# A change to a kernel

A Trainium2 kernel in Tile. Each change is traced through the code before it is run; then its result is given, and at the end why.

## The inputs

From the reference program:

~~~python
D_MODEL = 1024
BATCH = 1
SEQ = 256
DEPTH = 2
GRID_W = 64
CTX_LEN = 256
HEAD_DIM = 64
DIFF_HEADS = 4
DIFF_V_DIM = 2 * HEAD_DIM
WIN_Q_HEADS = 8
WIN_KV_HEADS = 2
WINDOW = 128
WIN_BLOCK = 128
Q_BLOCK = 128
ROPE_BASE = 10000.0
DIFF_QK_W = DIFF_HEADS * 2 * HEAD_DIM
DIFF_VW = DIFF_HEADS * DIFF_V_DIM
WIN_Q_W = WIN_Q_HEADS * HEAD_DIM
WIN_KV_W = WIN_KV_HEADS * HEAD_DIM
Q_W = DIFF_QK_W + WIN_Q_W
KV_W = DIFF_QK_W + DIFF_VW + 2 * WIN_KV_W
ATTN_PROJ_W = Q_W + KV_W
MIX_W = DIFF_VW + WIN_Q_W
HYENA_ORDER = 2
SHORT_CONV = 3
FILTER_EMB = 33
FILTER_HID = 64
FILTER_OUT_SCALE = 0.05
DECAY_TARGET = 1e-2
FAST_DECAY_PCT = 0.3
SLOW_DECAY_PCT = 1.5
N_EXPERTS = 16
N_GROUPS = 4
EXPERTS_PER_GROUP = N_EXPERTS // N_GROUPS
TOP_K = 2
EXPERT_FF = 1024
MOE_BLOCK = 128
LN_EPS = 1e-5
DEEPNORM_ALPHA = (2 * DEPTH) ** 0.25
DEEPNORM_BETA = (8 * DEPTH) ** -0.25
NEG_INF = -1e30
kernel_name = 'hybrid_diffattn_wingqa_hyena_groupmoe'
~~~

The reference program's inputs, by name, type and shape:

~~~text
x: float32 [1, 256, 1024]
c: float32 [1, 1024]
ctx: float32 [1, 256, 1024]
c_ctx: float32 [1024]
mod_w: float32 [2, 1024, 6144]
mod_b: float32 [2, 6144]
ln_g: float32 [2, 2, 1024]
ln_b: float32 [2, 2, 1024]
attn_w_in: float32 [1, 1024, 2304]
attn_lambda: float32 [1, 4, 64]
attn_subln_g: float32 [1, 128]
attn_sink: float32 [1, 8]
attn_w_out: float32 [1, 1024, 1024]
hy_w_in: float32 [1, 1024, 3072]
hy_conv_w: float32 [1, 3, 3072]
hy_conv_b: float32 [1, 3072]
hy_ffn_w_in: float32 [1, 33, 64]
hy_ffn_w_hid: float32 [1, 2, 64, 64]
hy_ffn_b: float32 [1, 3, 64]
hy_sin_freq: float32 [1, 3, 64]
hy_ffn_w_out: float32 [1, 64, 4096]
hy_skip: float32 [1, 2, 1024]
hy_w_out: float32 [1, 1024, 1024]
router_w: float32 [1024, 16]
router_bias: float32 [16]
exp_w_gate: float32 [2, 16, 1024, 1024]
exp_w_up: float32 [2, 16, 1024, 1024]
exp_w_down: float32 [2, 16, 1024, 1024]
~~~

## The kernel

This version passes the check below. Parts that the changes do not touch are left out, as marked.

~~~python
import math
from contextlib import ExitStack
import concourse.bass as bass
import concourse.tile as tile
from concourse import mybir
F32 = mybir.dt.float32
F32R = mybir.dt.float32r
BF16 = mybir.dt.bfloat16
I32 = mybir.dt.int32
AF = mybir.ActivationFunctionType
ALU = mybir.AluOpType
AX = mybir.AxisListType
ET = mybir.EngineType
PSUM = bass.MemoryType.PSUM
DRAM = bass.MemoryType.DRAM
N, D, NE, FF = 256, 1024, 16, 1024
KC = D // 128
ALPHA = 4 ** 0.25
EPS = 1e-5
LAM_INIT = 0.8 - 0.6 * math.exp(0.0)
NEG = -1e30
BIG = 1e30
PAD = -3e38
RING = 12
MORE = [4, 5]
DENSE = 2
ORDER = [2, 3, 4, 5, 6, 7, 8, 9, 10, 11, 12, 13]
# ... lines 28 to 39 stand in the diff
IOTAS = [32, 64]
MAGIC = 12582912.0
C_HI = 6.28125
C_LO = 2 * math.pi - 6.28125
PI_F = 3.1415925
OI = 0
OIO = 128
OKEY = OIO + 128 * len(IOTAS)
OI16 = OKEY + 16
OCAP = OI16 + 16
BKEEP = OCAP + 16
# ... lines 51 to 54 left out
def emit(tc, I, O):
# ... lines 56 to 58 left out
    with es:
        cp = es.enter_context(tc.tile_pool(name="cp", bufs=1))
# ... lines 61 to 66 left out
        def abank(i=None):
            if i is None:
                i = bturn[0]
                bturn[0] = (i + 1) % 6
            return accp.tile([128, 512], F32, name=f"acc{i}", tag=f"acc{i}")
# ... lines 72 to 77 left out
        slots = {"turn": RING - 1, "more": 0}
# ... lines 79 to 98 left out
        def load(src, shape, slot=None):
# ... lines 100 to 134 left out
        xs = cp.tile([128, 2, D], F32, name="xs")
        rw = cp.tile([128, KC, NE], F32, name="rw")
        rb = cp.tile([128, NE], F32, name="rb")
# ... lines 138 to 150 left out
        def setup(ip):
# ... lines 152 to 155 left out
            act.dma_start(out=xs, in_=I["x"].rearrange("o (t p) d -> p (o t) d", p=128))
# ... lines 157 to 174 left out
            pool.dma_start(out=rb, in_=I["router_bias"][None, :].to_broadcast([128, NE]))
# ... lines 176 to 204 left out
        def mod_vec(l, v):
# ... lines 206 to 220 left out
            def done():
                if v % 2 == 0:
                    sums[l] = abank()
# ... lines 224 to 231 left out
        def mod_fin(l, s, bank):
            mr = md.tile([128, 512], F32, name="mr", tag="mr")
            evac(mr, bank, "v")
# ... lines 235 to 254 left out
        def mod_first():
            for h in range(2):
                bank = abank()
                for i in range(4):
# ... lines 259 to 262 left out
                    for k in range(2):
                        for v in range(2):
                            j = 2 * k + v
                            pe.matmul(bank[32 * j:32 * j + 32, :], cz[:, 2 * i + k, :], w[:, k, v], start=(i == 0), stop=(i == 3),
                                      tile_position=(0, 32 * j))
                mr = md.tile([128, 512], F32, name="mr", tag="mr")
                evac(mr, bank, "v")
# ... lines 270 to 287 left out
        def ln_stats(r, e=0):
            st = sm.tile([128, 2, 6], F32, name="st")
            for hf in range(2):
                dve.bn_stats(st[:, hf, :], r[:, 512 * hf:512 * hf + 512])
# ... lines 292 to 298 left out
        def ln_core(r, xn, e=0, halves=1):
            mv, rs = ln_stats(r, e)
            w_ = D // halves
            for h in range(halves):
                s_ = slice(w_ * h, w_ * h + w_)
                dve.tensor_scalar(out=xn[:, s_], in0=r[:, s_], scalar1=mv[:, 0:1], scalar2=rs, op0=ALU.subtract, op1=ALU.mult)
        def transpose_affine(dstT, xn, sc, sh, t, bank=mbank):
            for c0 in range(0, KC, 4):
                tb = bank()
# ... lines 308 to 316 left out
            return a_.ins, d_.ins
# ... lines 318 to 325 left out
        def stage_h2():
            return hp.tile([128, 2, D], F32, name="h2", tag="h2")
        def mixer_tail(l, stage, mixT, wout, R):
            g1b = mod_bc(stage, l, 0, "g1b", sp)
            early = expert_loads(l, 0, most=MORE[l], new=True)
# ... lines 331 to 333 left out
            h2 = stage_h2()
            lg = abank()
            rws = stage.tile([128, KC, 32], F32, name="rws", tag="rws")
            dve.memset(rws, 0.0)
            dve.tensor_tensor(out=rws[:, :, 0:16], in0=rw, in1=ca[:, :, None].to_broadcast([128, KC, NE]), op=ALU.mult)
# ... lines 339 to 343 left out
            def project(t, banks, kh):
                for kc, hf in kh:
                    m = pe.matmul(banks[hf], mixT[:, kc, 128 * t:128 * t + 128], wout[kc // 2][:, kc % 2, 512 * hf:512 * hf + 512],
                                  start=(kc == 0), stop=(kc == KC - 1))
                return m.ins
            def normalize(t, banks):
                r = rr_[t]
                for hf in range(2):
                    s_ = slice(512 * hf, 512 * hf + 512)
                    dve.tensor_tensor(out=r[:, s_], in0=banks[hf], in1=g1b[:, s_], op=ALU.mult)
                    dve.scalar_tensor_tensor(out=r[:, s_], in0=xs[:, t, s_], scalar=ALPHA, in1=r[:, s_],
                                             op0=ALU.mult, op1=ALU.add)
                ln_core(r, h2[:, t, :], halves=2)
            def logits(t, engs):
                for c0 in range(0, KC, 4):
                    tb = mbank()
                    for dc in range(c0, c0 + 4):
                        pe.transpose(tb[:, 128 * (dc - c0):128 * (dc - c0) + 128], h2[:, t, 128 * dc:128 * dc + 128], ident)
# ... lines 362 to 370 left out
            prj = [[abank(), abank()] for _ in range(2)]
            project(0, prj[0], [(kc, hf) for kc in range(KC) for hf in range(2)])
            normalize(0, prj[0])
            m = project(1, prj[1], [(kc, hf) for hf in range(2) for kc in range(KC)])
            with tc.issue_after(m):
# ... lines 376 to 380 left out
            first = expert_loads(l, 0, have=early)
# ... lines 382 to 391 left out
            R["h2T"] = xnT
# ... lines 393 to 434 left out
            ws = rp.tile([128, 2], F32, name="r_ws", tag="r_ws", bufs=1)
            dve.scalar_tensor_tensor(out=R["sort"][:, 0], in0=rk[:, 32:48], scalar=16.0, in1=keyc, op0=ALU.mult, op1=ALU.add)
            dve.tensor_tensor(out=R["rank"], in0=rk[:, 0:32].rearrange("p (t e) -> p t e", t=2), in1=off, op=ALU.add)
            def weights():
                for t in range(2):
                    dve.scalar_tensor_tensor(out=sc[:, t, :], in0=e_[:, t, :], scalar=rsum[:, t:t + 1], in1=M[:, t, :], op0=ALU.mult, op1=ALU.mult)
                dve.tensor_reduce(out=ws, in_=sc, axis=AX.X, op=ALU.add)
                dve.reciprocal(ws, ws)
                dve.tensor_tensor(out=R["wt"], in0=sc, in1=ws[:, :, None].to_broadcast([128, 2, 16]), op=ALU.mult)
            def permute(mp):
                key, key2, srt = (R["sort"][:, i] for i in range(3))
# ... lines 446 to 448 left out
                ki = R["ints"][:, 2]
                dve.tensor_copy(ki, srt)
                dve.tensor_scalar(out=R["ints"][:, 0], in0=ki, scalar1=4, scalar2=511, op0=ALU.arith_shift_right, op1=ALU.bitwise_and)
                dve.tensor_scalar(out=R["ints"][:, 1], in0=ki, scalar1=15, scalar2=15, op0=ALU.bitwise_and, op1=ALU.bitwise_xor)
                dve.tensor_copy(key, R["ints"][:, 0])
                dve.tensor_tensor(out=key2, in0=key, in1=capc, op=ALU.is_gt)
                dve.tensor_reduce(out=key[:, 0:1], in_=key2, axis=AX.X, op=ALU.max)
                dve.tensor_copy(R["ints"][:, 3], key2)
                dve.tensor_copy(R["ints"][:, 2], key)
                dve.tensor_scalar(out=key2, in0=R["ints"][:, 0], scalar1=key[:, 0:1], scalar2=None, op0=ALU.add)
                dve.tensor_copy(R["ints"][:, 4], key2)
                big, Q = (mp.tile([128, 512], F32, name="s_B", tag=f"{t_}", bufs=1)[:, :n_] for t_, n_ in (("ac", 512), ("yb", 256)))
                big = big.rearrange("p (a b c) -> p a b c", a=2, b=16)
                Q = Q.rearrange("p (b c) -> p b c", b=16)
                num = mp.tile([128, 16], F32, name="s_num", tag="s_num", bufs=1)
                dve.tensor_copy(num, R["ints"][:, 1])
                dve.tensor_tensor(out=Q, in0=num[:, :, None].to_broadcast([128, 16, 16]), in1=i16[:, None, :].to_broadcast([128, 16, 16]),
                                  op=ALU.is_equal)
                for nm in ("rank", "wt"):
                    dve.tensor_tensor(out=big, in0=R[nm][:, :, None, :].to_broadcast([128, 2, 16, 16]),
                                      in1=Q[:, None].to_broadcast([128, 2, 16, 16]), op=ALU.mult)
                    dve.tensor_reduce(out=R[nm + "P"], in_=big, axis=AX.X, op=ALU.add)
            R["permute"], R["weights"] = permute, weights
            return h2, first
        def expert_of(l, nm, idx):
            return I[nm][l, idx] if isinstance(idx, int) else I[nm][l, bass.ds(idx, 1)].rearrange("o k f -> (o k) f")
        def expert_loads(l, idx, have=(), most=12, new=False):
            def src(nm, i):
                return expert_of(l, nm, idx)[256 * i:256 * i + 256, :].rearrange("(k p) f -> p k f", p=128)
            order = [(nm, i) for i in range(4) for nm in ("exp_w_gate", "exp_w_up")] + [("exp_w_down", i) for i in range(4)]
            ts = list(have)
            for nm, i in order[len(ts):]:
                ts.append(load(src(nm, i), [2, 1024], slot=len(ts) if new else None))
                if len(ts) == most:
                    break
            return ts
        class Expert:
            def __init__(self, mp, S, tab, h2, mod, g2):
                self.S, self.G, self.nn, self.mp, self.tab, self.h2, self.g2 = S, 128 // S, D * S // 128, mp, tab, h2, g2
                self.nb, self.mod = self.nn // 128, mod
                self.bank, self.mis = [abank(i) for i in range(6)], [mbank(i) for i in range(2)]
            def t(self, shape, name, bufs=1):
                return self.mp.tile(shape, F32, name=name, tag=name, bufs=bufs)
            def pick(self, between=None):
                S, nn = self.S, self.nn
                rank, wt = self.tab
                Pu, self.Pw = self.t([128, 2, 64], "Pu"), self.t([128, 2, 128], "Pw", 2)
                for t in range(2):
                    dve.tensor_scalar(out=Pu[:, t, 0:S], in0=iot[S][:, 0:S], scalar1=rank[:, t], scalar2=None, op0=ALU.is_equal)
                if between:
                    between()
                gb = self.mis[0]
                for t in range(2):
                    for j in range(self.G):
                        pe.matmul(gb[S * j:S * j + S, 0:nn], Pu[:, t, 0:S], self.h2[:, t, nn * j:nn * j + nn],
                                  start=(t == 0), stop=(t == 1), tile_position=(0, S * j))
                for t in range(2):
                    dve.tensor_scalar(out=self.Pw[:, t, :], in0=iot[S], scalar1=rank[:, t], scalar2=wt[:, t],
                                      op0=ALU.is_equal, op1=ALU.mult)
                self.xg = self.t([128, 512], "xg")
                evac(self.xg[:, 0:nn], gb[:, 0:nn], "a")
            def turn_in(self):
                S, nn, nb = self.S, self.nn, self.nb
                tb = self.mis[1]
                for b in range(nb):
                    pe.transpose(tb[:, 128 * b:128 * b + 128], self.xg[:, 128 * b:128 * b + 128], ident)
                self.xe = self.t([128, 512], "xe")[:, 0:KC * S].rearrange("p (k s) -> p k s", s=S)
                v = self.xe.rearrange("p (j b) s -> p b j s", b=nb)
                sc, sh = (m.rearrange("p (j b) -> p b j", b=nb)[:, :, :, None].to_broadcast([128, nb, self.G, S]) for m in self.mod)
                dve.tensor_tensor(out=v, in0=tb[:, 0:nn].rearrange("p (b j s) -> p b j s", b=nb, s=S), in1=sc, op=ALU.mult)
                return dve.tensor_tensor(out=v, in0=v, in1=sh, op=ALU.add).ins
            def weights_in(self):
                tb = self.mis[0]
                for t in range(2):
                    pe.transpose(tb[:, 128 * t:128 * t + 128], self.Pw[:, t, :], ident)
                self.PT = self.t([128, N], "PT", 2)
                evac(self.PT, tb[:, 0:N], "v")
            def up(self):
                S, nn, A = self.S, self.nn, self.bank[0:2]
                for kc in range(KC):
                    for m in range(2):
                        w = self.w[kc // 2 * 2 + m][:, kc % 2, :]
                        for j in range(self.G):
                            pe.matmul(A[m][S * j:S * j + S, 0:nn], self.xe[:, kc, :], w[:, nn * j:nn * j + nn],
                                      tile_position=(0, S * j), start=(kc == 0), stop=(kc == KC - 1))
                self.ac = self.t([128, 512], "ac")[:, 0:nn]
                act.activation(self.ac, A[0][:, 0:nn], AF.Silu)
                dve.tensor_tensor(out=self.ac, in0=self.ac, in1=A[1][:, 0:nn], op=ALU.mult)
            def turn_mid(self):
                nb, tb = self.nb, self.bank[0]
                for b in range(nb):
                    pe.transpose(tb[:, 128 * b:128 * b + 128], self.ac[:, 128 * b:128 * b + 128], ident)
                self.aT = self.t([128, 4, 128], "aT")
                evac(self.aT[:, 0:nb], tb[:, 0:self.nn].rearrange("p (a b) -> p a b", b=128), "a")
            def down(self):
                S, G, nn, nb, y = self.S, self.G, self.nn, self.nb, self.bank[2]
                for kc in range(KC):
                    w = self.w[8 + kc // 2][:, kc % 2, :]
                    lhs = self.aT[:, kc % nb, S * (kc // nb):S * (kc // nb) + S]
                    for q in range(G):
                        pe.matmul(y[S * q:S * q + S, 0:nn], lhs, w[:, nn * q:nn * q + nn], tile_position=(0, S * q),
                                  start=(kc == 0), stop=(kc == KC - 1))
                self.yb = self.t([128, 512], "yb")
                g2b, g2r = self.g2
                if S == 32:
                    dve.tensor_tensor(out=self.yb[:, 0:nn], in0=y[:, 0:nn], in1=g2r, op=ALU.mult)
                else:
                    for q in range(G):
                        r = slice(S * q, S * q + S)
                        dve.tensor_tensor(out=self.yb[r, 0:nn], in0=y[r, 0:nn], in1=g2b[r, nn * q:nn * q + nn], op=ALU.mult)
            def back(self):
                S, G, nn = self.S, self.G, self.nn
                ob = [self.bank[i] for i in (4, 5, 3, 2)]
                for t in range(2):
                    for q in range(G):
                        r = slice(S * q, S * q + S)
                        o = ob[q][:, nn * t:nn * t + nn] if S == 32 else ob[2 * t + q]
                        pe.matmul(o, self.PT[r, 128 * t:128 * t + 128], self.yb[r, 0:nn], start=True, stop=True, tile_position=(S * q, 0))
                for q in range(4):
                    if S == 32:
                        x_, o = xs[:, :, nn * q:nn * q + nn], ob[q].rearrange("p (t n) -> p t n", t=2)
                    else:
                        x_, o = xs[:, q // 2, nn * (q % 2):nn * (q % 2) + nn], ob[q]
                    dve.tensor_tensor(out=x_, in0=x_, in1=o, op=ALU.add)
        def dense_loads(l, ix, half, down):
            if down:
                w = expert_of(l, "exp_w_down", ix)
                return [load(w[512 * half + 256 * i:512 * half + 256 * i + 256, :].rearrange("(k p) f -> p k f", p=128), [2, 1024]) for i in range(2)]
            ws = [expert_of(l, nm, ix) for nm in ("exp_w_gate", "exp_w_up")]
            return [[load(w[512 * i:512 * i + 512, 512 * half:512 * half + 512].rearrange("(k p) f -> p k f", p=128), [4, 512]) for i in range(2)]
                    for w in ws]
        def dense_up(mp, bank, ws, h2T):
            hid = mp.tile([128, 4, N], F32, name="hid", tag="hid", bufs=1)
            for fb in range(4):
                b = bank[4 + fb % 2]
                for m in range(2):
                    for kc in range(KC):
                        pe.matmul(b[:, N * m:N * m + N], ws[m][kc // 4][:, kc % 4, 128 * fb:128 * fb + 128], h2T[:, kc, :],
                                  start=(kc == 0), stop=(kc == KC - 1))
                act.activation(hid[:, fb, :], b[:, 0:N], AF.Silu)
                dve.tensor_tensor(out=hid[:, fb, :], in0=hid[:, fb, :], in1=b[:, N:2 * N], op=ALU.mult)
            return hid
        def dense_down(mp, bank, ws, hid, wt, g2b):
            for hf in range(2):
                s_ = slice(512 * hf, 512 * hf + 512)
                for t in range(2):
                    b = bank[4 + t]
                    for fb in range(4):
                        pe.matmul(b, hid[:, fb, 128 * t:128 * t + 128], ws[fb // 2][:, fb % 2, s_], start=(fb == 0), stop=(fb == 3))
                    o = mp.tile([128, 512], F32, name="do", tag="do", bufs=2)
                    dve.scalar_tensor_tensor(out=o, in0=b, scalar=wt[:, t], in1=g2b[:, s_], op0=ALU.mult, op1=ALU.mult)
                    dve.tensor_tensor(out=xs[:, t, s_], in0=xs[:, t, s_], in1=o, op=ALU.add)
        ENG = [ET.PE, ET.Activation, ET.DVE, ET.Pool, ET.SP]
        def moe(l, h2, R, first, filler):
            with tc.tile_pool(name=f"mp{l}", bufs=2, reuse_waits="tile") as mp:
                g2b = mod_bc(mp, l, 1, "g2b", pool)
                g2r = mp.tile([128, 256], F32, name="g2r", tag="g2r", bufs=1)
                for q in range(4):
                    pool.dma_start(out=g2r[32 * q:32 * q + 32, :], in_=mdram[l, 1].rearrange("a b -> (a b)")[None, 256 * q:256 * q + 256].to_broadcast([32, 256]))
                h2T, ints = R["h2T"], R["ints"]
                def place(p):
                    return p if p < 2 else ORDER[p - 2] + 2
                def expert(p):
                    i = place(p)
                    tab = (R["rank"][:, :, 0:1], R["wt"][:, :, 0:1]) if p == 0 else (R["rankP"][:, :, i:i + 1], R["wtP"][:, :, i:i + 1])
                    return Expert(mp, SLOTS[i], tab, h2, (fold[:, l, 0], fold[:, l, 1]), (g2b, g2r))
                def number(row, i, engines, top):
                    return nc.values_load(ints[0:1, row, i:i + 1], engines=engines, min_val=0, max_val=top)
                lng = row_bc(mp, I["ln_g"][l, 0:1, :], "hid", pool)
                lnb = [mp.tile([128, 512], F32, name="do", tag="do", bufs=2) for _ in range(2)]
                for hf in range(2):
                    pool.dma_start(out=lnb[hf], in_=I["ln_b"][l, 0:1, 512 * hf:512 * hf + 512].to_broadcast([128, 512]))
                E = expert(0)
                E.pick(R["weights"])
# ... lines 623 to 665 stand in the diff
                        E.w = expert_loads(l, number(1, place(p), [ET.SP], NE - 1))
                        E.pick()
                        E.turn_in()
                        E.up()
                        E.weights_in()
                        E.turn_mid()
                        E.down()
                        E.back()
                        if p + 1 < NPOS:
                            rare(p + 1)
                        else:
                            with tc.If(number(2, 0, ENG, 1) > 0):
                                beyond()
                def beyond():
                    cap = mp.tile([128, 16], F32, name="cap", tag="cap", bufs=1)
                    dve.tensor_copy(cap, capc)
                    bank = [abank(i) for i in range(6)]
                    with tc.For_i(0, NE):
                        with tc.If(number(3, 0, ENG, 1) > 0):
                            ix = number(1, 0, [ET.SP], NE - 1)
                            wl = mp.tile([128, 2, 1], F32, name="wl", tag="wl", bufs=1)
                            for t in range(2):
                                dve.scalar_tensor_tensor(out=wl[:, t, :], in0=R["rankP"][:, t, 0:1], scalar=cap[:, 0:1], in1=R["wtP"][:, t, 0:1],
                                                         op0=ALU.is_ge, op1=ALU.mult)
                            for half in range(2):
                                hd = dense_up(mp, bank, dense_loads(l, ix, half, 0), h2T)
                                dense_down(mp, bank, dense_loads(l, ix, half, 1), hd, wl, g2b)
                        mv_ = mp.tile([128, 6, 16], F32, name="mv_", tag="mv_", bufs=1)
                        ni = mp.tile([128, 5, 16], I32, name="ni", tag="ni", bufs=1)
                        dve.tensor_copy(ni, ints)
                        dve.tensor_copy(ints[:, :, 0:15], ni[:, :, 1:16])
                        for i, nm in enumerate(("rankP", "wtP")):
                            dve.tensor_copy(mv_[:, 2 * i:2 * i + 2], R[nm])
# ... lines 699 to 705 stand in the diff
                        ln_core(xs[:, t, :], xs[:, t, :], 1)
        hp = es.enter_context(tc.tile_pool(name="hp", bufs=1))
        def hm(shape, nm):
            return hp.tile(shape, F32, name=nm, tag="h2")
        rp = es.enter_context(tc.tile_pool(name="rp", bufs=1))
        def routing_tables():
            r = {nm: rp.tile([128, 2, 16], F32, name=nm, tag=nm, bufs=2) for nm in ("rank", "wt", "rankP", "wtP")}
            r["sort"] = rp.tile([128, 3, 16], F32, name="sort", tag="sort")
            r["ints"] = rp.tile([128, 5, 16], I32, name="ints", tag="ints", bufs=2)
            return r
        R = routing_tables()
        mixT = hm([128, KC, N], "mixT")
        with tc.tile_pool(name="s0", bufs=1) as s0:
# ... lines 719 to 725 left out
            for dc in range(KC):
                tb = mbank()
                for t in range(4):
                    src = xs[:, t, :] if t < 2 else ctx3[:, t - 2, :]
# ... lines 730 to 732 left out
            for h in mod_first():
                dcs = slice(4 * h, 4 * h + 4)
# ... lines 735 to 747 left out
            def tmp(nm="tmp"):
# ... lines 749 to 760 left out
            def proj(c0, width, toks, fin):
                st = {}
                def piece(t):
# ... lines 764 to 768 left out
                    bank = abank()
                    for kc in range(KC):
                        pe.matmul(bank[:, 0:width], hT[:, kc, 128 * t:128 * t + 128], st["w"][kc // per][:, kc % per, :],
                                  start=(kc == 0), stop=(kc == KC - 1))
                    fin(t, bank)
                return [lambda t=t: piece(t) for t in toks]
            def fin_ka(t, bank):
                o = tmp()
                if t < 2:
                    do_rope(o.rearrange("p (h g d) -> p h g d", d=64, g=2), bank.rearrange("p (h g d) -> p h g d", d=64, g=2), t, 8)
                else:
                    evac(o, bank, "a")
# ... lines 781 to 784 left out
            def fin_q(dst, pair):
                def fin(t, bank):
                    o = s0.tile([128, 4, 3, 64], F32, name="zq", tag="zq")
                    pool.memset(o[:, :, 1, :], 0.0)
                    do_rope(o[:, :, 0::2, :], pair(bank), t, 8)
                    for half in range(2):
                        tb = mbank()
                        for b in range(4):
                            src = o[:, b].rearrange("p c d -> p (c d)")[:, 64 * half:64 * half + 128]
                            pe.transpose(tb[:, 128 * b:128 * b + 128], src, ident)
                        evac(dst(half)[:, :, 128 * t:128 * t + 128], tb.rearrange("p (a b) -> p a b", a=4), "a")
# ... lines 796 to 798 left out
            def fin_va(t, bank):
                evac(va[:, t, :], bank, "a")
            def fin_kw(t, bank):
                o = tmp()[:, 0:128]
                v4 = lambda x_: x_.rearrange("p (a g d) -> p a g d", g=2, d=64)
                if t < 2:
                    do_rope(v4(o), v4(bank[:, 0:128]), t, 2)
                else:
                    evac(o, bank[:, 0:128], "a")
# ... lines 808 to 810 left out
                evac(vw[:, t, :], bank[:, 128:256], "a")
# ... lines 812 to 819 left out
            def diff_scores(h, qc):
                mx = sm.tile([128, 2], F32, name="mx")
                sums = sm.tile([128, 2], F32, name="sums")
                bk = [abank(), abank()]
# ... lines 824 to 844 left out
            def win_scores(hp_, qc):
# ... lines 846 to 848 left out
                bk = [abank(), abank()]
# ... lines 850 to 893 left out
            kb = [abank() for _ in range(4)]
# ... lines 895 to 943 left out
        if True:
            wo = out_weights(I["attn_w_out"][0])
            rmore = more_ring(0)
            with tc.tile_pool(name="s0b", bufs=1, reuse_waits="tile") as s0b:
                h2, first = mixer_tail(0, s0b, mixT, wo, R)
# ... lines 949 to 951 left out
        def filt_mlp():
# ... lines 953 to 966 left out
            hid = zT
            kdim = 33
            for a in range(3):
                b = mbank()
                w = hfi if a == 0 else hfh[:, a - 1, :]
                pe.matmul(b[0:64, 0:N], w, hid[0:kdim, :], start=True, stop=True)
# ... lines 973 to 982 left out
                hid, kdim = h, 64
# ... lines 984 to 987 left out
            fl_state["hs"] = hs
        def spec_loads(o, q):
            c0 = FQ * q
            fwo = fp.tile([128, FQ], F32, name="fwo", tag="fwo")
            fov = I["hy_ffn_w_out"][0].rearrange("k (a o c) -> a k o c", a=2, o=2)
            for a in range(2):
                pool.dma_start(out=fwo[64 * a:64 * a + 64, :], in_=fov[a, :, o, c0:c0 + FQ])
            if o == 0:
                fl_state["dec"] = fp.tile([128, 2, FQ], F32, name="dec", tag="dec")
                pool.dma_start(out=fl_state["dec"], in_=I["cst_decay"][:, c0:c0 + FQ].rearrange("(t p) c -> p t c", p=128))
            skr = fp.tile([1, FQ], F32, name="skr", tag="skr")
            pool.dma_start(out=skr, in_=I["hy_skip"][:, o, c0:c0 + FQ])
            fl_state["in"] = fwo, fl_state["dec"], skr
        def filt_spec(o, q):
            hs, FF = fl_state["hs"], fl_state["FF"]
            c0 = FQ * q
            fwo, dec, skr = fl_state["in"]
            PM = fp.tile([128, 2, 2, FQ], F32, name="PM", tag="PM")
            for t in range(2):
                b = abank()
                for a in range(2):
                    pe.matmul(b[:, FQ * a:FQ * a + FQ], hs[:, a, 128 * t:128 * t + 128], fwo, start=True, stop=True)
                dve.tensor_tensor(out=PM[:, t], in0=b[:, 0:2 * FQ].rearrange("p (a c) -> p a c", a=2),
                                  in1=dec[:, t, None, :].to_broadcast([128, 2, FQ]), op=ALU.mult)
            dve.tensor_tensor(out=PM[0:1, 0, 0, :], in0=PM[0:1, 0, 0, :], in1=skr, op=ALU.add)
            sg = fp.tile([128, 4, FQ], F32, name="stg", tag="stg")
            for c in range(4):
                b = abank()
                for t in range(2):
                    pe.matmul(b[:, 0:FQ], FF[:, t, c, :], PM[:, t, c % 2, :], start=(t == 0), stop=(t == 1))
                evac(sg[:, c, :], b[:, 0:FQ], "v")
            pool.dma_start(out=spec[o, :, :, c0:c0 + FQ].rearrange("j p c -> p j c"), in_=sg)
        oq = [(o, q) for q in range(D // FQ) for o in range(2)]
        def filler(p):
            if p == 0:
                filt_mlp()
                spec_loads(*oq[0])
            for i in [i for i, p_ in enumerate(FILL) if p_ == p]:
                filt_spec(*oq[i])
                if i + 1 < len(oq):
                    spec_loads(*oq[i + 1])
        def win_tile(s, i, slot=None):
            return load(wi[512 * i:512 * i + 512, 512 * s:512 * s + 512].rearrange("(k p) n -> p k n", p=128), [4, 512], slot=slot)
# ... lines 1031 to 1037 stand in the diff
            hTh = hm([128, KC, N], "hTh")
            with tc.tile_pool(name="s1a", bufs=1) as sa:
                x1T = sa.tile([128, 2, D], F32, name="x1T")
                vT = sa.tile([128, 2, D], F32, name="vT")
                scr = {nm: sa.tile([128, 2, 512], F32, name=nm) for nm in ("ed", "su", "ms", "md")}
                hT = sa.tile([128, KC, N], F32, name="hT1", tag="hT1")
# ... lines 1044 to 1050 stand in the diff
                    wsp[s] = [[wtile().rearrange("p (k n) -> p k n", k=4) for _ in range(2)] for w in ws]
                    for i in range(2):
                        for k in range(0, 4, 2):
                            split(ws[i][:, k:k + 2], wsp[s][i][1][:, k:k + 2], wsp[s][i][0][:, k:k + 2], pool if (i, k) in WPOOL[s] else dve)
                win_loads(0)
                for t in range(2):
                    last = transpose_affine(hT, xs, fold1[:, 0], fold1[:, 1], t, abank if t else mbank)
                with tc.issue_after(last[0]), tc.issue_after(last[1]):
                    for t in range(2):
                        split(hT[:, :, 128 * t:128 * t + 128], hTh[:, :, 128 * t:128 * t + 128], hTl[:, :, 128 * t:128 * t + 128])
                    win_loads(1)
                gb = sa.tile([128, 2, D], F32, name="gb", tag="Y", bufs=2)
                for a, nm in enumerate(("ln_g", "ln_b")):
                    pool.dma_start(out=gb[:, a], in_=I[nm][0, 1:2, :].to_broadcast([128, D]))
# ... lines 1065 to 1069 left out
                def win(s):
                    for cc in range(4):
                        ch = 4 * s + cc
                        b = abank()
# ... lines 1074 to 1080 left out
                        act.activation(u, b[:, 0:N], AF.Identity, bias=ccol[:, 72 + ch:73 + ch], scale=ccol[:, 24 + ch:25 + ch])
                        dve.scalar_tensor_tensor(out=u[:, 1:N], in0=b[:, 0:N - 1], scalar=ccol[:, ch:ch + 1], in1=u[:, 1:N],
                                                 op0=ALU.mult, op1=ALU.add)
                        dve.scalar_tensor_tensor(out=u[:, 0:N - 1], in0=b[:, 1:N], scalar=ccol[:, 48 + ch:49 + ch], in1=u[:, 0:N - 1],
                                                 op0=ALU.mult, op1=ALU.add)
                        if s < 4:
                            tb = mbank()
                            for t in range(2):
                                pe.transpose(tb[:, 128 * t:128 * t + 128], u[:, t::2], ident)
                            dst = vT if s < 2 else x1T
                            c1 = 128 * (ch % 8)
# ... lines 1092 to 1097 stand in the diff
                    for c in range(2):
                        be, bg = abank(), abank()
                        pe.matmul(be, FW[:, c, :], src[:, 0, s_], start=True, stop=True)
                        pe.matmul(bg, FW[:, 2 + c, :], src[:, 1, s_], start=True, stop=True)
                        act.activation(ed[:, c], be, AF.Copy)
                        dve.tensor_tensor(out=su[:, c], in0=bg, in1=ed[:, c], op=ALU.add)
                        dve.tensor_tensor(out=ed[:, c], in0=ed[:, c], in1=bg, op=ALU.subtract)
                    prods = []
                    eng = dve
                    for nm, v, H in (("ms", su, sp_[0]), ("md", ed, sp_[1])):
                        sh = [128, 2, 512]
                        m = scr[nm]
                        eng.tensor_tensor(out=m, in0=v, in1=H[:, 0:1, s_].to_broadcast(sh), op=ALU.mult)
                        eng.tensor_tensor(out=v, in0=v, in1=H[:, 1:2, s_].to_broadcast(sh), op=ALU.mult)
                        eng.tensor_tensor(out=m[:, 0], in0=m[:, 0], in1=v[:, 1], op=ALU.subtract)
                        eng.tensor_tensor(out=m[:, 1], in0=m[:, 1], in1=v[:, 0], op=ALU.add)
# ... lines 1114 to 1120 stand in the diff
                    for t in range(2):
                        b = abank()
                        for c in range(2):
                            pe.matmul(b, IW[:, 2 * t + c, :], Y[:, t, c, :], start=(c == 0), stop=(c == 1))
                        dve.tensor_tensor(out=vT[:, t, s_], in0=b, in1=x1T[:, t, s_], op=ALU.mult)
                def inv2(Y, s):
                    for cc in range(4):
                        b = abank()
                        for t in range(2):
                            for c in range(2):
                                pe.matmul(b[:, 128 * t:128 * t + 128], Y[:, t, c, 128 * cc:128 * cc + 128], IW[:, 2 * t + c, :],
                                          start=(c == 0), stop=(c == 1))
                        ch = 4 * s + cc
                        eo = lambda a: a[:, ch, :].rearrange("p (j t) -> p t j", t=2)
                        dve.tensor_tensor(out=eo(z2T), in0=b[:, 0:N].rearrange("p (t j) -> p t j", t=2), in1=eo(x2c), op=ALU.mult)
                win(0)
                sp0 = spec_load(0)
# ... lines 1138 to 1146 stand in the diff
                inv1(A0, 0)
                sp1 = spec_load(1)
                win_loads(4)
                win(3)
                inv1(A1, 1)
                B0 = fwd(vT, sp1, 0)
                win_loads(5)
                hTl2 = sa.tile([128, KC, N], F32, name="hTl2", tag="hT1")
                act.activation(r_(hTl2[:, :, :]), hTl, AF.Copy)
                x2c = sa.tile([128, KC, N], F32, name="x2c", tag="x2c")
# ... lines 1157 to 1165 left out
            with tc.tile_pool(name="s1b", bufs=1, reuse_waits="tile") as s1b:
                h2, first = mixer_tail(1, s1b, z2T, wo, R)
        gp = es.enter_context(tc.tile_pool(name="gp", bufs=1, reuse_waits="tile", side="right"))
        gbf = gp.tile([128, 2, D], F32, name="gbf")
        for a, nm in enumerate(("ln_g", "ln_b")):
            pool.dma_start(out=gbf[:, a], in_=I[nm][1, 1:2, :].to_broadcast([128, D]))
        moe(1, h2, R, first, None)
        ov = O["out"].rearrange("o (t p) d -> p (o t) d", p=128)
        st = [ln_stats(xs[:, t, :], 1) for t in range(2)]
        for t in range(2):
            mv, rs = st[t]
            for hf in range(2):
                s_ = slice(512 * hf, 512 * hf + 512)
                dve.scalar_tensor_tensor(out=xs[:, t, s_], in0=xs[:, t, s_], scalar=mv[:, 0:1], in1=gbf[:, 0, s_], op0=ALU.subtract, op1=ALU.mult)
                dve.scalar_tensor_tensor(out=xs[:, t, s_], in0=xs[:, t, s_], scalar=rs, in1=gbf[:, 1, s_], op0=ALU.mult, op1=ALU.add)
                if t:
                    (act if hf else sp).dma_start(out=ov[:, t, s_], in_=xs[:, t, s_])
            if t == 0:
                sp.dma_start(out=ov[:, t, :], in_=xs[:, t, :])
# ... lines 1185 to 1222 left out
def kernel(**inputs):
# ... lines 1224 to 1227 left out
    arrays, I = {}, {}
    every = {k: np.ascontiguousarray(inputs[k]) for k in _INS}
    every.update(constants())
    for name, a in every.items():
        arrays[f"in_{name}"] = a
        I[name] = nc.dram_tensor(f"in_{name}", a.shape, mybir.dt.from_np(a.dtype), kind="ExternalInput").ap()
# ... lines 1234 to 1238 left out
~~~

## The check

Each version is built for the chip and then run in the instruction-level simulator with its race detector on. The run must end, and the outputs must be finite and agree with the reference within bounds. A version can fail by a data race, a semaphore race, a deadlock, NaN or inf, wrong values, a read of memory that it has not written, or a refusal by the build. The simulator fills memory that was never written with NaN and refuses most reads of bytes that still belong to an earlier tile. Tile gives a tile its slot at its first write; tiles of one tag take their slots in the order in which the code first writes them, while other ready work may be reordered; a deadlock over slots is found when the kernel is built. The race detector takes semaphore waits and drains, with what follows from them, as order. Queue order serves between TensorE's matmuls and transposes, except in the row-tile case below; on another engine it does not order a compute instruction's write after an earlier compute instruction's read, whatever the distance. It also counts as data races, when nothing orders them, two engines on one PSUM bank and 32-partition quadrant, reads included; two matmuls from different row tiles of one tiling mode into one bank and quadrant; and two Pool instructions in which different Q7 cores both read or both write the same 16 partitions, the cores being counted from each operand's start partition. A wait on an engine's compute instruction covers its earlier compute instructions. Most reads of SBUF or PSUM bytes last written under another tensor's name are refused, padding included.

## Change 1, to the kernel above

~~~diff
--- before.py
+++ after.py
@@ -28,12 +28,13 @@
 NPOS = 2 + len(ORDER)
 SLOTS = [32, 32, 256, 256, 64, 64] + [32] * 10
 PIECES = {1 + i: (i // 4, i // 2 % 2, i % 2) for i in range(4 * DENSE)}
-FILL = [0, 8, 9, 9, 10, 10, 11, 11]
+FILL = [0, 0, 4, 6, 8, 8, 9, 9]
 MODS = (12, 34)
 MLAG = 2
 RLAG = 3
-RARE = 12
-NAHEAD = 1
+RARE = 10
+NEST = 8
+NAHEAD = 4
 WPOOL = [[]] * 6
 WSPLIT = [1, 2, 3, 4, 5]
 FQ = 256
@@ -623,43 +624,6 @@
                 with tc.issue_after(E.turn_in()):
                     R["permute"](mp)
                 second = expert_loads(l, 1, most=MORE[l])
-                hid, last = {}, None
-                for p in range(RARE):
-                    if p == 0:
-                        E.w = first
-                    else:
-                        ix = number(1, place(p), [ET.SP], NE - 1) if p > 1 else 1
-                        E.w = expert_loads(l, ix, have=second if p == 1 else (), most=8)
-                        if p in PIECES:
-                            r, half, down = PIECES[p]
-                            dw = dense_loads(l, number(1, 2 + r, [ET.SP], NE - 1), half, down)
-                        E.w = expert_loads(l, ix, have=E.w)
-                    E.up()
-                    if last:
-                        last.back()
-                    nxt = expert(p + 1) if p + 1 < RARE else None
-                    if nxt:
-                        nxt.pick()
-                    if p == 0:
-                        for t in range(2):
-                            dve.tensor_tensor(out=xs[:, t, :], in0=h2[:, t, :], in1=lng, op=ALU.mult)
-                            for hf in range(2):
-                                s_ = slice(512 * hf, 512 * hf + 512)
-                                dve.tensor_tensor(out=xs[:, t, s_], in0=xs[:, t, s_], in1=lnb[hf], op=ALU.add)
-                    E.turn_mid()
-                    if p in PIECES:
-                        if down:
-                            dense_down(mp, E.bank, dw, hid[r], R["wtP"][:, :, 2 + r:3 + r], g2b)
-                        else:
-                            hid[r] = dense_up(mp, E.bank, dw, h2T)
-                    if filler:
-                        filler(p)
-                    if nxt:
-                        nxt.turn_in()
-                    E.weights_in()
-                    E.down()
-                    E, last = nxt, E
-                last.back()
                 def rare(p):
                     with tc.If(number(4, place(p), ENG, N + 1) > 0):
                         E = expert(p)
@@ -699,7 +663,50 @@
                             dve.tensor_copy(R[nm][:, :, 0:15], mv_[:, 2 * i:2 * i + 2, 1:16])
                         dve.tensor_copy(mv_[:, 4], cap)
                         dve.tensor_copy(cap[:, 0:15], mv_[:, 4, 1:16])
-                rare(RARE)
+                hid, last = {}, None
+                for p in range(RARE):
+                    if p == NEST:
+                        last.back()
+                        last = None
+                        rare(RARE)
+                        E = expert(p)
+                        E.pick()
+                        E.turn_in()
+                    if p == 0:
+                        E.w = first
+                    else:
+                        ix = number(1, place(p), [ET.SP], NE - 1) if p > 1 else 1
+                        E.w = expert_loads(l, ix, have=second if p == 1 else (), most=8)
+                        if p in PIECES:
+                            r, half, down = PIECES[p]
+                            dw = dense_loads(l, number(1, 2 + r, [ET.SP], NE - 1), half, down)
+                        E.w = expert_loads(l, ix, have=E.w)
+                    E.up()
+                    if last:
+                        last.back()
+                    nxt = expert(p + 1) if p + 1 < RARE and p + 1 != NEST else None
+                    if nxt:
+                        nxt.pick()
+                    if p == 0:
+                        for t in range(2):
+                            dve.tensor_tensor(out=xs[:, t, :], in0=h2[:, t, :], in1=lng, op=ALU.mult)
+                            for hf in range(2):
+                                s_ = slice(512 * hf, 512 * hf + 512)
+                                dve.tensor_tensor(out=xs[:, t, s_], in0=xs[:, t, s_], in1=lnb[hf], op=ALU.add)
+                    E.turn_mid()
+                    if p in PIECES:
+                        if down:
+                            dense_down(mp, E.bank, dw, hid[r], R["wtP"][:, :, 2 + r:3 + r], g2b)
+                        else:
+                            hid[r] = dense_up(mp, E.bank, dw, h2T)
+                    if filler:
+                        filler(p)
+                    if nxt:
+                        nxt.turn_in()
+                    E.weights_in()
+                    E.down()
+                    E, last = nxt, E
+                last.back()
                 act.activation(dumm, epsc[:, 0:1], AF.Sqrt)
                 if l == 0:
                     for t in range(2):
@@ -1031,7 +1038,7 @@
         with tc.tile_pool(name="fp", bufs=1, reuse_waits="tile", side="right") as fp:
             wi = I["hy_w_in"][0]
             moe(0, h2, R, first, filler)
-            ws0 = [win_tile(0, i, -1) for i in range(NAHEAD)]
+            ws0 = [win_tile(j // 2, j % 2, -1) for j in range(NAHEAD)]
         less_ring(rmore)
         R = routing_tables()
         if True:
@@ -1044,7 +1051,7 @@
                 hTl = sa.tile([128, KC, N], F32, name="hTl", tag="x2c")
                 wsp = {}
                 def win_loads(s):
-                    ws = [win_tile(s, i) if s or i >= NAHEAD else ws0[i] for i in range(2)]
+                    ws = [ws0[j] if j < NAHEAD else win_tile(s, j % 2) for j in (2 * s, 2 * s + 1)]
                     if s not in WSPLIT:
                         wsp[s] = [(w, w) for w in ws]
                         return
@@ -1092,6 +1099,7 @@
                             evac(dst[:, :, c1:c1 + 128], tb[:, 0:N].rearrange("p (a b) -> p a b", a=2), "a")
                 def spec_load(o):
                     return [load(spec[o, 2 * i:2 * i + 2].rearrange("a p c -> p a c"), [2, 1024]) for i in range(2)]
+                st_ = {}
                 def fwd(src, sp_, s):
                     s_ = slice(512 * s, 512 * s + 512)
                     ed, su = scr["ed"], scr["su"]
@@ -1114,7 +1122,8 @@
                         prods.append(m)
                     Y = sa.tile([128, 2, 2, 512], F32, name="Y", tag="Y", bufs=2)
                     for c, op in enumerate((ALU.add, ALU.subtract)):
-                        dve.tensor_tensor(out=Y[:, c], in0=prods[0], in1=prods[1], op=op)
+                        m = dve.tensor_tensor(out=Y[:, c], in0=prods[0], in1=prods[1], op=op)
+                    st_["last"] = m.ins
                     return Y
                 def inv1(Y, s):
                     s_ = slice(512 * s, 512 * s + 512)
@@ -1138,9 +1147,10 @@
                 win_loads(2)
                 win(1)
                 A0 = fwd(vT, sp0, 0)
-                for t in range(2):
-                    dve.tensor_tensor(out=xs[:, t, :], in0=xs[:, t, :], in1=gb[:, 0], op=ALU.mult)
-                    dve.tensor_tensor(out=xs[:, t, :], in0=xs[:, t, :], in1=gb[:, 1], op=ALU.add)
+                with tc.issue_after(st_["last"]):
+                    for t in range(2):
+                        dve.tensor_tensor(out=xs[:, t, :], in0=xs[:, t, :], in1=gb[:, 0], op=ALU.mult)
+                        dve.tensor_tensor(out=xs[:, t, :], in0=xs[:, t, :], in1=gb[:, 1], op=ALU.add)
                 win_loads(3)
                 win(2)
                 A1 = fwd(vT, sp0, 1)
~~~

### Trace

1. Hunks, in order.
 - Constants: `FILL` is re-placed, `RARE` goes 12→10, `NEST = 8` is new, `NAHEAD` goes 1→4. These touch loop trips, ring loads and filter work.
 - First `moe` hunk: the main loop is removed from in front of `rare` and `beyond`.
 - Second `moe` hunk: the loop returns after them, and at `p == NEST` it calls `last.back()`, `rare(RARE)`, then `expert(8)`, `pick`, `turn_in`. It touches mp tags, the ring, `abank(0..5)`, `mbank(0..1)` and the tables.
 - `ws0`: four win tiles with slot -1 instead of one.
 - `win_loads`: index `j` in (2s, 2s+1).
 - `st_ = {}`, the `m` capture in `fwd`, and `st_["last"] = m.ins`.
 - `issue_after(st_["last"])` around the four DVE operations on `xs`.

2. `FILL = [0, 0, 4, 6, 8, 8, 9, 9]`. With `FQ = 256` and D = 1024, `oq` has 4·2 = 8 entries, matching eight positions. Does every position get visited? `filler(p)` runs for p = 0..9, and the largest entry is 9. At p = 0, `filt_mlp()` and `spec_loads(*oq[0])` come first, then i = 0 and 1, each loading the next. The order of i stays 0..7, so `fl_state["in"]` always holds the set for the piece being computed. `dec` is loaded at o = 0 and reused at o = 1. This closes at `for i in [i for i, p_ in enumerate(FILL) if p_ == p]`.

3. Loop trips. p = 0: `E.w = first`, `last` is None, nxt = expert(1). p = 1: `second` is extended, and piece (0,0,0) runs. p = 6: nxt = expert(7). p = 7: `p + 1 != NEST` is false, so nxt = None; `pick` and `turn_in` are skipped, and `E, last = None, E7`. p = 8: `last.back()` finishes expert 7, `last = None`, the rare chain is emitted, and expert 8 is made with `pick` and `turn_in` before `E.up()`. p = 9: nxt = None because 10 < 10 is false; then `last.back()` follows the loop. Each `back` runs once and no `None` is dereferenced.

4. Does the chain cover the same experts? `rare(10)` to `rare(13)`, since `NPOS = 2 + 12 = 14`, then `beyond()`. With `place(p) = ORDER[p-2]+2`, positions 10..13 are places 12..15, and 8 and 9 are places 10 and 11. Together with 0..7 nothing is lost. The guard is `number(4, place(p), ENG, N + 1) > 0`. Row 4 is count plus the overflow flag, so skipping an empty place costs nothing. Whether the rest of the chain is empty when place 12 is depends on the sort, in lines left out.

5. What state does `beyond` leave? It does `dve.tensor_copy(ints[:, :, 0:15], ni[:, :, 1:16])`, and the same for `rankP` and `wtP`, for sixteen trips of `tc.For_i(0, NE)`. Formerly nothing read those tables afterwards. Now p = 8 and 9 read `number(1, place(p), ...)` and `rankP[:, :, 10]`, and p = 8 reads `R["wtP"][:, :, 3:4]`. After sixteen shifts each entry equals old entry 15. Where an input overflows a cap, positions 8 and 9 would compute the wrong experts. That needs `number(2, 0, ENG, 1) > 0` at run time, which the printed inputs do not decide. It is a possible wrong-value fault, so the next question is what happens at build regardless of inputs.

6. Which tiles are live across the inserted chain? `PIECES` has keys 1..8, from `1 + i` for i in range(8). i = 6, p = 7: (6//4, 6//2%2, 6%2) = (1, 1, 0), an up piece: `hid[1] = dense_up(mp, E.bank, dw, h2T)`. i = 7, p = 8: (1, 1, 1), a down piece: `dense_down(mp, E.bank, dw, hid[1], ...)`. So `hid[1]` is written at p = 7 and read at p = 8. `NEST` is 8, so the chain stands exactly between them.

7. Does the chain use that tile's slot? `dense_up` does `mp.tile([128, 4, N], F32, name="hid", tag="hid", bufs=1)`. `beyond` calls `dense_up(mp, bank, dense_loads(l, ix, half, 0), h2T)` with the same `mp`, hence the same tag and one slot. Instructions in a conditional body are built whether or not it is entered. The code order for tag `hid` from p = 7 on is: the p = 7 tile, the `beyond` tile for half 0, the `beyond` tile for half 1. The first `activation(hid[:, fb, :], ...)` in `beyond` needs the slot, which is released only after all accessors of the p = 7 tile, among them the matmuls of `dense_down` at p = 8.

8. Could those matmuls be scheduled ahead of the conditional? They write `bank[4 + t]` of expert 8, tags `acc4` and `acc5`. The chain's experts write tiles of those tags in `back` (`ob` takes banks 4, 5, 3, 2), and `beyond` writes them through its own `bank` list. Those first writes precede expert 8's in code order, so expert 8's bank tiles must come after the whole chain. The weights `dw` at p = 8 come from the ring as well, after the chain's twelve loads per expert. The conditional is also one discrete unit in scheduling, so the matmuls cannot slip into its middle before the `hid` write.

9. The cycle: the conditional containing `beyond` waits for slot `hid`; the slot waits for `dense_down` at p = 8; `dense_down` waits for `acc4`/`acc5`, held behind the conditional. It closes on every schedule and for any input, first in `moe(0, ...)`. In the removed loop `rare(RARE)` stood after the last piece, so the p = 8 reader was already past. No second buffer exists: `bufs=1` is explicit.

10. Other tags over the chain: expert 7's `PT`, `yb` and banks are finished by `last.back()` before `rare`. Expert 8's `Pu`, `Pw`, `xg`, `xe` are first written after it. `do` tiles are consumed inside each `dense_down`. Only `hid` straddles.

11. `NAHEAD = 4`: ws0[j] = `win_tile(j // 2, j % 2, -1)`, and `win_loads(s)` for s = 0, 1 picks j = 0..3, with j % 2 matching; s ≥ 2 loads fresh. Indices agree. What slot -1 does in `load` is in lines left out, so its ring order is not judged.

12. `st_["last"] = m.ins` is set before `A0 = fwd(vT, sp0, 0)` returns, so the name exists at `issue_after`. The added edge orders DVE after an earlier DVE instruction that does not depend on `xs`. `gb` has tag `Y` with two buffers: `gb` and A0's Y fill them. A1's Y waits for the release of `gb`, whose `xs` readers do not wait for A1. No cycle there.

13. Weighing. The slot cycle on `hid` is certain and met while the kernel is being built. The table shifting of step 5 is conditional and lies behind it. The forecast is that the build finds a deadlock over the `hid` slot between `beyond` and `dense_down` at p = 8.

Verdict before the run: it deadlocks (chance of passing: 5 in 100).

### Result

The version deadlocked.

~~~text
DeadlockException: Deadlock detected!
Tile fwo_5157 (needed by I-5158, InstDMACopy from kernel.py::1001) is waiting for a slot of tag 'fwo' (without tag= or offset=, a tile's tag is its name) of pool 'fp' (bufs=1); all of that tag's slots are held by fwo_3526.
Tile skr_5160 (needed by I-5161, InstDMACopy from kernel.py::1006) is waiting for a slot of tag 'skr' (without tag= or offset=, a tile's tag is its name) of pool 'fp' (bufs=1); all of that tag's slots are held by skr_3531.
Tile dec_5193 (needed by I-5194, InstDMACopy from kernel.py::1004) is waiting for a slot of tag 'dec' (without tag= or offset=, a tile's tag is its name) of pool 'fp' (bufs=1); all of that tag's slots are held by dec_3529.
Tile hid_4701 (needed by I-3848, BassTileConditionalBlock from kernel.py::628) is waiting for a slot of tag 'hid' (without tag= or offset=, a tile's tag is its name) of pool 'mp0' (bufs=1); all of that tag's slots are held by hid_3711.
If the tiles on a line above must be live at the same time, raise bufs= for their tag or give some of them another tag.
  line 1245, in kernel: with tile.TileContext(nc) as tc:
~~~

## Trying a fix

Steps 6 to 9 found it: `hid_4701` is needed by conditional I-3848 while `hid_3711`, read at p = 8, holds the only buffer; the `fp` lines likely follow from it. `NEST = 8` must clear the last piece. Step 5's shifted tables need restoring too.

~~~diff
--- before.py
+++ after.py
@@ -34,5 +34,5 @@
 RLAG = 3
 RARE = 10
-NEST = 8
+NEST = 9
 NAHEAD = 4
 WPOOL = [[]] * 6
@@ -659,7 +659,9 @@
                         dve.tensor_copy(ni, ints)
                         dve.tensor_copy(ints[:, :, 0:15], ni[:, :, 1:16])
+                        dve.tensor_copy(ints[:, :, 15:16], ni[:, :, 0:1])
                         for i, nm in enumerate(("rankP", "wtP")):
                             dve.tensor_copy(mv_[:, 2 * i:2 * i + 2], R[nm])
                             dve.tensor_copy(R[nm][:, :, 0:15], mv_[:, 2 * i:2 * i + 2, 1:16])
+                            dve.tensor_copy(R[nm][:, :, 15:16], mv_[:, 2 * i:2 * i + 2, 0:1])
                         dve.tensor_copy(mv_[:, 4], cap)
                         dve.tensor_copy(cap[:, 0:15], mv_[:, 4, 1:16])
~~~

The down piece at p = 8 now reads `hid` before the chain, which still stands ahead of p = 9. Sixteen rotations of sixteen columns restore the tables that p = 9 reads, while trip i still sees entry i in column 0. No tile grows. The remaining risks are the slot -1 ring handling of four early window tiles, in left-out lines, and filter tiles live across the conditional, whose tags the chain does not use. Chance of passing: 80 in 100.

The patched version deadlocked.

~~~text
DeadlockException: Deadlock detected!
Tile dec_4074 (needed by I-4075, InstDMACopy from kernel.py::1006) is waiting for a slot of tag 'dec' (without tag= or offset=, a tile's tag is its name) of pool 'fp' (bufs=1); all of that tag's slots are held by dec_3529.
Tile skr_4076 (needed by I-4077, InstDMACopy from kernel.py::1008) is waiting for a slot of tag 'skr' (without tag= or offset=, a tile's tag is its name) of pool 'fp' (bufs=1); all of that tag's slots are held by skr_4041.
Tile acc4_4029 (needed by I-4030, InstMatmult from kernel.py::1026) is waiting for a slot of tag 'acc4' (without tag= or offset=, a tile's tag is its name) of pool 'accp' (bufs=1); all of that tag's slots are held by acc4_3711.
[cut]
~~~

### A second try, on top of the first

The `hid` line is gone from the printed part of the message, which is cut; a second fault it hid now shows. `acc4_4029` is a second-stage bank of `filt_spec`; by the code it belongs to p = 8, and `acc4_3711` is then `bank[4]` of expert 8. `dense_down` writes that bank before the filler, and `back` keeps it until p = 9. `FILL` puts two pieces at p = 8. The first cannot finish with `PM` until `back` frees `acc4`. The second needs `PM` before its banks clear. Expert 8's `down` needs `acc2`, first written after the second piece's `acc2`, and `back` needs `down`: a cycle. `dec_4074` and `skr_4076` wait behind it. The former list paired pieces only where no dense piece runs. One 8 must become 9; positions 4 and 6 hold one each, and 0 and 9 have no dense piece.

~~~diff
--- before.py
+++ after.py
@@ -29,5 +29,5 @@
 SLOTS = [32, 32, 256, 256, 64, 64] + [32] * 10
 PIECES = {1 + i: (i // 4, i // 2 % 2, i % 2) for i in range(4 * DENSE)}
-FILL = [0, 0, 4, 6, 8, 8, 9, 9]
+FILL = [0, 0, 4, 6, 8, 9, 9, 9]
 MODS = (12, 34)
 MLAG = 2
~~~

One filter piece at p = 8 matches the passing kernel: its late banks wait for expert 8's `back`, while `acc2` clears without a second `PM`. The three pieces at p = 9 run before expert 9 writes banks 2 to 5, so they only follow one another. `oq` order and `dec` reuse hold. The cut message may hide more, and the slot -1 loads and the filter tiles beside the conditional remain unproved. Chance of passing: 80 in 100.

The patched version passed the check.

The run confirms that the two patches together pass; it was not on a chip. They cure both slot cycles for the check. `NEST = 9` gives up one of the two positions after the chain, and `FILL` moves one filter piece to p = 9. For the first cycle, a tag of its own for the tile in `beyond` would be another place to mend, if space allows. The printed part of the second message names `acc4`; the links through `PM` and `acc2` are read from the code. No run tested the table rotation alone. The first try's "The remaining risks are" is false: the paired pieces at p = 8 were another. The second try's "they only follow one another" is false: the pieces at p = 9 also wait for the chain's banks and for expert 9's banks 0 and 1, none of which waits for them.

## Why change 1 failed

Three rules decide the first cycle: the code's `tag="hid", bufs=1` gives one slot, Tile schedules a conditional as one unit, untaken body included, and tiles of one tag are first written in code order, which keeps the `acc4` and `acc5` tiles of the reader at p = 8 behind the chain. In the passing kernel `rare(RARE)` followed the whole loop, after the last piece's reader, which protected these lines.

The second cycle rests on that order of first writes too: each tile of a tag with one slot waits for the last use of the one before. A bank written by a dense piece stays held until that expert's `back`. Everything which `back` needs must therefore be able to finish without another tile in that bank. One filter piece between them satisfies this; two linked by the single `PM` do not. The former `FILL` put one piece at p = 8 and paired pieces only from p = 9 on, where `PIECES` has no key. The changed `FILL` removed that protection, and the build showed it only once the `hid` cycle was gone.

On a chip. The build stops while the instructions are being ordered, so no program exists and nothing reaches a chip.

The trace in hindsight. Steps 6 to 9 decided the first fault, and the first run's message confirms the `hid` cycle.

Step 2 checked the order and the count of the filter pieces, not their slots. It passed over the pair at p = 8, the second fault.

Step 5: "p = 8 and 9 read" `rankP[:, :, 10]` is false for p = 9, whose place is 11.

Step 10: "Only `hid` straddles" is false: `fwo`, `dec` and `skr` also straddle, though the chain does not use their tags.

Step 12: "does not depend on `xs`" is false: `vT` derives from `hT`, made from `xs`; no cycle follows.

Step 5's shift fault was never run in the failing version, whose build stopped. 

Step 8's ring argument rested on left-out lines. Steps 4 and 11 left the sort and slot -1 open.

To carry over. When a conditional block is moved into the middle of a loop, list every tag its body writes, untaken branches included, and check that the tiles of such a tag that are written before the block and read after it leave the block the slots it needs, unless their readers can be scheduled before the block. When filler work is re-placed, check which slots the surrounding code holds across each of its positions, and whether their release waits for the filler.
